# Paired hi/lo operands for the attention-value and GLA products, with a new SBUF budget

A Trainium2 kernel in Tile, reviewed for correctness before it was run.

## The reference

~~~python
import math
import jax, jax.numpy as jnp
from jax import lax
import numpy as np
D_MODEL = 1024
BATCH = 1
SEQ = 256
DEPTH = 2
CHUNK = 64
Q_BLOCK = 128
EPS = 1e-6
GLA_HEADS = 4
GLA_DK = 64
GLA_DV = 128
GLA_RANK = 16
GLA_TAU = 16.0
DSA_HEADS = 4
DSA_HD = 128
IDX_HEADS = 8
IDX_HD = 64
TOPK_MAX = 256
DIFF_HEADS = 4
DIFF_HD = 64
BR_W = 512
N_BRANCH = 3
SIZES = [
    GLA_HEADS * GLA_DK, GLA_HEADS * GLA_DK, GLA_HEADS * GLA_DV, GLA_RANK, BR_W,
    DSA_HEADS * DSA_HD, DSA_HEADS * DSA_HD, DSA_HEADS * DSA_HD,
    IDX_HEADS * IDX_HD, IDX_HD, IDX_HEADS, BR_W,
    DIFF_HEADS * 2 * DIFF_HD, DIFF_HEADS * 2 * DIFF_HD, DIFF_HEADS * 2 * DIFF_HD, BR_W,
    N_BRANCH * D_MODEL,
]
N_IN = int(sum(SIZES))
SPLIT_AT = [int(s) for s in np.cumsum(SIZES)[:-1]]
kernel_name = "hybrid_gla_dsa_diff_chunk_causal"
F32 = jnp.float32
def _rms(x, g=None):
    xf = x.astype(F32)
    y = xf * lax.rsqrt(jnp.mean(xf * xf, axis=-1, keepdims=True) + EPS)
    if g is not None:
        y = y * g.astype(F32)
    return y.astype(x.dtype)
def _chunk_visible(start, n_q, n_k):
    pos_q = start + jnp.arange(n_q)
    vis_end = (pos_q // CHUNK + 1) * CHUNK
    return jnp.arange(n_k)[None, :] < vis_end[:, None]
def _to_blocks(a, nb):
    return a.reshape((a.shape[0], nb, Q_BLOCK) + a.shape[2:]).swapaxes(0, 1)
def _gla(q, k, v, a_lr, wa2, ba, norm_g):
    B, T, _ = q.shape
    nc = T // CHUNK
    shp = (B, nc, CHUNK, GLA_HEADS)
    q = q.astype(F32).reshape(shp + (GLA_DK,)) * GLA_DK ** -0.5
    k = k.astype(F32).reshape(shp + (GLA_DK,))
    v = v.astype(F32).reshape(shp + (GLA_DV,))
    log_a = jax.nn.log_sigmoid((a_lr @ wa2 + ba).astype(F32)) / GLA_TAU
    log_a = log_a.reshape(shp + (GLA_DK,))
    cum = jnp.cumsum(log_a, axis=2)
    total = cum[:, :, -1]
    k_dec = k * jnp.exp(total[:, :, None] - cum)
    u = jnp.einsum('bnchk,bnchv->nbhkv', k_dec, v)
    decay = jnp.exp(total).transpose(1, 0, 2, 3)
    def step(S, inp):
        a, uc = inp
        S = a[..., None] * S + uc
        return S, S
    S0 = jnp.zeros((B, GLA_HEADS, GLA_DK, GLA_DV), F32)
    _, states = lax.scan(step, S0, (decay, u))
    o = jnp.einsum('bnchk,nbhkv->bnchv', q, states)
    o = _rms(o, norm_g)
    return o.reshape(B, T, GLA_HEADS * GLA_DV)
def _dsa(q, k, v, iq, ik, iw, qn_g, kn_g):
    B, T, _ = q.shape
    nb = T // Q_BLOCK
    topk = min(TOPK_MAX, T // 4)
    q = _rms(q.reshape(B, T, DSA_HEADS, DSA_HD), qn_g)
    k = _rms(k.reshape(B, T, DSA_HEADS, DSA_HD), kn_g)
    v = v.reshape(B, T, DSA_HEADS, DSA_HD)
    iq = iq.reshape(B, T, IDX_HEADS, IDX_HD)
    iw = iw.astype(F32) * IDX_HEADS ** -0.5
    starts = jnp.arange(nb) * Q_BLOCK
    def one(inp):
        qb, iqb, iwb, start = inp
        allowed = _chunk_visible(start, Q_BLOCK, T)
        dots = jnp.einsum('bqhd,bsd->bqhs', iqb, ik, preferred_element_type=F32) * IDX_HD ** -0.5
        score = jnp.einsum('bqhs,bqh->bqs', jax.nn.relu(dots), iwb)
        score = jnp.where(allowed[None], score, -jnp.inf)
        top_val, top_idx = lax.top_k(score, topk)
        valid = jnp.isfinite(top_val)
        k_sel = jax.vmap(lambda kk, ii: kk[ii])(k, top_idx)
        v_sel = jax.vmap(lambda vv, ii: vv[ii])(v, top_idx)
        logits = jnp.einsum('bqhd,bqshd->bhqs', qb, k_sel, preferred_element_type=F32) * DSA_HD ** -0.5
        logits = jnp.where(valid[:, None], logits, -jnp.inf)
        p = jax.nn.softmax(logits, axis=-1).astype(v.dtype)
        return jnp.einsum('bhqs,bqshd->bqhd', p, v_sel)
    out = lax.map(one, (_to_blocks(q, nb), _to_blocks(iq, nb), _to_blocks(iw, nb), starts))
    return out.swapaxes(0, 1).reshape(B, T, DSA_HEADS * DSA_HD)
def _diff(q, k, v, qn_g, kn_g, lq1, lk1, lq2, lk2, lambda_init):
    B, T, _ = q.shape
    nb = T // Q_BLOCK
    q = _rms(q.reshape(B, T, DIFF_HEADS, 2, DIFF_HD), qn_g)
    k = _rms(k.reshape(B, T, DIFF_HEADS, 2, DIFF_HD), kn_g)
    v = v.reshape(B, T, DIFF_HEADS, 2 * DIFF_HD)
    lam = (jnp.exp(jnp.sum(lq1.astype(F32) * lk1.astype(F32)))
           - jnp.exp(jnp.sum(lq2.astype(F32) * lk2.astype(F32))) + lambda_init)
    starts = jnp.arange(nb) * Q_BLOCK
    def one(inp):
        qb, start = inp
        allowed = _chunk_visible(start, Q_BLOCK, T)
        logits = jnp.einsum('bqhcd,bshcd->bhcqs', qb, k, preferred_element_type=F32) * DIFF_HD ** -0.5
        logits = jnp.where(allowed, logits, -jnp.inf)
        p = jax.nn.softmax(logits, axis=-1)
        attn = (p[:, :, 0] - lam * p[:, :, 1]).astype(v.dtype)
        return jnp.einsum('bhqs,bshd->bqhd', attn, v)
    out = lax.map(one, (_to_blocks(q, nb), starts)).swapaxes(0, 1)
    out = _rms(out) * (1.0 - lambda_init)
    return out.reshape(B, T, DIFF_HEADS * 2 * DIFF_HD)
def setup_inputs(seed: int = 0) -> dict:
    key = jax.random.key(seed)
    ks = jax.random.split(key, 16)
    nrm = jax.random.normal
    L = DEPTH
    return {
        "x": nrm(ks[0], (BATCH, SEQ, D_MODEL), F32),
        "norm_g": 1.0 + 0.02 * nrm(ks[1], (L, D_MODEL), F32),
        "w_in": nrm(ks[2], (L, D_MODEL, N_IN), F32) * D_MODEL ** -0.5,
        "gla_wa2": nrm(ks[3], (L, GLA_RANK, GLA_HEADS * GLA_DK), F32) * GLA_RANK ** -0.5,
        "gla_ba": 1.0 + 0.1 * nrm(ks[4], (L, GLA_HEADS * GLA_DK), F32),
        "gla_norm_g": 1.0 + 0.02 * nrm(ks[5], (L, GLA_DV), F32),
        "dsa_qn_g": 1.0 + 0.02 * nrm(ks[6], (L, DSA_HD), F32),
        "dsa_kn_g": 1.0 + 0.02 * nrm(ks[7], (L, DSA_HD), F32),
        "diff_qn_g": 1.0 + 0.02 * nrm(ks[8], (L, DIFF_HD), F32),
        "diff_kn_g": 1.0 + 0.02 * nrm(ks[9], (L, DIFF_HD), F32),
        "diff_lq1": 0.1 * nrm(ks[10], (L, DIFF_HD), F32),
        "diff_lk1": 0.1 * nrm(ks[11], (L, DIFF_HD), F32),
        "diff_lq2": 0.1 * nrm(ks[12], (L, DIFF_HD), F32),
        "diff_lk2": 0.1 * nrm(ks[13], (L, DIFF_HD), F32),
        "w_br": nrm(ks[14], (L, N_BRANCH, BR_W, D_MODEL), F32) * BR_W ** -0.5,
        "w_out": nrm(ks[15], (L, D_MODEL, D_MODEL), F32) * D_MODEL ** -0.5,
    }
def reference(x, norm_g, w_in, gla_wa2, gla_ba, gla_norm_g, dsa_qn_g, dsa_kn_g, diff_qn_g, diff_kn_g,
              diff_lq1, diff_lk1, diff_lq2, diff_lk2, w_br, w_out):
    B, T, _ = x.shape
    for l in range(DEPTH):
        h = _rms(x, norm_g[l])
        proj = h @ w_in[l]
        (gq, gk, gv, ga, gz, bq, bk, bv, iq, ik, iw, bz,
         cq, ck, cv, cz, gate) = jnp.split(proj, SPLIT_AT, axis=-1)
        lambda_init = 0.8 - 0.6 * math.exp(-0.3 * l)
        y_a = _gla(gq, gk, gv, ga, gla_wa2[l], gla_ba[l], gla_norm_g[l]).astype(x.dtype) * jax.nn.silu(gz)
        y_b = _dsa(bq, bk, bv, iq, ik, iw, dsa_qn_g[l], dsa_kn_g[l]) * jax.nn.silu(bz)
        y_c = _diff(cq, ck, cv, diff_qn_g[l], diff_kn_g[l], diff_lq1[l], diff_lk1[l],
                    diff_lq2[l], diff_lk2[l], lambda_init) * jax.nn.silu(cz)
        g = jax.nn.sigmoid(gate.reshape(B, T, N_BRANCH, D_MODEL))
        merged = (g[:, :, 0] * (y_a @ w_br[l, 0])
                  + g[:, :, 1] * (y_b @ w_br[l, 1])
                  + g[:, :, 2] * (y_c @ w_br[l, 2]))
        x = x + merged @ w_out[l]
    return x
_drawn_inputs = setup_inputs
def setup_inputs(seed=0):
    import zlib
    import numpy as np
    out = dict(_drawn_inputs(seed))
    spreads = {}
    factors = {'gla_norm_g': 5.429,
     'dsa_qn_g': 8.0,
     'dsa_kn_g': 8.0,
     'diff_qn_g': 6.161,
     'diff_kn_g': 6.248,
     'diff_lq1': 3.288,
     'diff_lk1': 4.727,
     'diff_lq2': 8.0,
     'diff_lk2': 8.0}
    for name, (base, spread) in spreads.items():
        noise = np.random.default_rng([zlib.crc32(name.encode()), seed]).standard_normal(out[name].shape)
        drawn = base * np.exp(spread * noise) if base else spread * noise
        out[name] = __import__('jax').numpy.asarray(drawn.astype(out[name].dtype))
    for name, factor in factors.items():
        out[name] = (out[name] * factor).astype(out[name].dtype)
    return out
~~~

## The kernel before

This version passed the check below.

~~~python
import math
from contextlib import ExitStack
import concourse.bass as bass
import concourse.tile as tile
from concourse import mybir
from concourse._compat import with_exitstack
F32 = mybir.dt.float32
F32R = mybir.dt.float32r
BF16 = mybir.dt.bfloat16
AF = mybir.ActivationFunctionType
OP = mybir.AluOpType
AX = mybir.AxisListType.X
PSUM = bass.MemoryType.PSUM
L, T, D, BR = 2, 256, 1024, 512
NB = 3
P = 128
NOSYNC = mybir.DependencyInfo(mybir.DependencyClass.NoSync, mybir.DependencyReason.DATA)
CH = 512
KD8 = D // P
EPS = 1e-6
SMALL = 104
TOPK = 64
HALVES = ((slice(0, 64), slice(64, 128)), (slice(64, 128), slice(0, 64)))
NEG = -1e30
MASKED = -3.0e38
TAKEN = -3.4028234e38
COL = dict(gq=0, gk=256, gv=512, ga=1024, gz=1040, bq=1552, bk=2064, bv=2576, iq=3088, ik=3600,
           iw=3664, bz=3672, cq=4184, ck=4696, cv=5208, cz=5720, gate=6232)
ORDER = ["bq", "cq", "ck", "gate2", "cz", "bk", "cv", "gq", "iq", "bv", "gv", "gz", "bz", "gate0", "gate3",
         "gate4", "br0", "gate5", "gate1", "br1", "out00", "out10", "out01", "out11"]
BRANCHES = (0, 2, 1)
UNIT, NUNIT = {}, 0
for _c in ORDER:
    UNIT[_c] = NUNIT
    NUNIT += 2 * NB if _c.startswith("br") else 2 if _c.startswith("out") else 4
def columns(*widths):
    at, res = 0, {}
    for name, w in widths:
        res[name] = (at, at + w)
        at += w
    return res, at
PK, NPK = columns(("ind", 2), ("qg", L), ("kg", L), ("dqg", L), ("dkg", L), ("glag", L * P))
PT, NPT = columns(("m0", P), ("m1", P), ("lam", L * 4 * 64))
HOLD = 3
MERGE_WAIT = 4
WARM = 10
AHEAD1 = 2
FIRST = 1
Y = dict(sm0=0, qk0=1, qk=3, dsa0=6, dec0=8, diff0=1, gla0=0, att0=3, top=1, blog=2, bpT=11, by=6, clog=4,
         cpT=2, cy=2, za=17, q2=5, st=27, go=9)
BUFS = dict(w2=6, kp=25, w4=6, ev=2, raw=5, wt=6, ahead=21)
@with_exitstack
def trunk(ctx: ExitStack, tc: tile.TileContext, x_in, units, wsmall, eye, pack, ptmp, wa2b, out):
    nc = tc.nc
    V, A, G, TE = nc.vector, nc.scalar, nc.gpsimd, nc.tensor
    cp = ctx.enter_context(tc.tile_pool(name="cp", bufs=1))
    wp = ctx.enter_context(tc.tile_pool(name="wp", bufs=1))
    sp = ctx.enter_context(tc.tile_pool(name="sp", bufs=1))
    pp = ctx.enter_context(tc.tile_pool(name="pp", bufs=4, space=PSUM))
    cnt = [0]
    def nm(s):
        cnt[0] += 1
        return f"{s}_{cnt[0]}"
    def w2(shape, dt=F32, n="w2"):
        return sp.tile(shape, dt, tag="w2", bufs=BUFS["w2"], name=nm(n))
    def ev(shape, dt=F32, n="ev"):
        return sp.tile(shape, dt, tag="ev", bufs=BUFS["ev"], name=nm(n))
    def kp(shape, dt=F32, n="kp"):
        return sp.tile(shape, dt, tag="kp", bufs=BUFS["kp"], name=nm(n))
    def w4(shape, dt=F32, n="w4"):
        return sp.tile(shape, dt, tag="w4", bufs=BUFS["w4"], name=nm(n))
    def tiny(w, n="t"):
        return sp.tile([P, w], F32, tag="tiny", bufs=24, name=nm(n))
    def pj(shape, n="pj"):
        return pp.tile(shape, F32, tag="pj", bufs=4, name=nm(n))
    def at(shape, n="at"):
        return pp.tile(shape, F32, tag="at", bufs=4, name=nm(n))
    half = cp.tile([P, 16], F32, name="half")
    warm = cp.tile([P, 16], F32, name="warm")
    hTh = cp.tile([P, KD8, T], F32R, name="hTh")
    hTl = cp.tile([P, KD8, T], F32R, name="hTl")
    x = cp.tile([P, 2, D], F32, name="x")
    HV = [slice(h * 512, h * 512 + 512) for h in range(2)]
    def xload(t):
        for h in HV:
            nc.sync.dma_start(x[:, t, h], x_in[t * P:(t + 1) * P, h])
    eyeg = cp.tile([P, P + L * KD8], F32, name="eyeg")
    ident, gT = eyeg[:, :P], eyeg[:, P:]
    pk = cp.tile([P, NPK], F32, name="pk")
    wah = cp.tile([P, L, 256], F32R, name="wah")
    wal = cp.tile([P, L, 256], F32R, name="wal")
    def pkc(name, a=0, b=None):
        s, e = PK[name]
        return pk[:, s + a:(e if b is None else s + b)]
    def ptc(pt, name, a=0, b=None):
        s, e = PT[name]
        return pt[:, s + a:(e if b is None else s + b)]
    class Stream:
        def __init__(self):
            self.made, self.splits, self.after = [], [], {}
        def hold(self, j, evac):
            if j < len(self.splits):
                for a, b in zip(self.splits[j], evac):
                    tc.add_manual_dep(a.ins, b.ins.name, NOSYNC, reason="order")
            else:
                self.after[j] = evac
        def need(self, i, ahead=None):
            ahead = BUFS["ahead"] if ahead is None else ahead
            while len(self.made) < min(L * NUNIT, i + 1 + ahead):
                j = len(self.made)
                raw = wp.tile([P, 1024], F32, tag="raw", bufs=BUFS["raw"], name=nm("raw"))
                nc.sync.dma_start(raw, units[j])
                hi = wp.tile([P, 1024], F32R, tag="whi", bufs=BUFS["wt"], name=nm("whi"))
                lo = wp.tile([P, 1024], F32R, tag="wlo", bufs=BUFS["wt"], name=nm("wlo"))
                self.splits.append((A.activation(hi, raw, AF.Copy), V.tensor_sub(lo, raw, hi.bitcast(F32))))
                if j in self.after:
                    self.hold(j, self.after[j])
                self.made.append((hi.rearrange("p (k n) -> p k n", k=2), lo.rearrange("p (k n) -> p k n", k=2)))
            return self.made[i]
    ws = Stream()
    class Flow:
        def __init__(self):
            self.tasks, self.done = [], set()
        def start(self, gen, wait, need=()):
            self.tasks.append([wait, set(need), gen])
        def pump(self):
            for task in list(self.tasks):
                if not task[1] <= self.done:
                    continue
                if task[0] > 0:
                    task[0] -= 1
                    continue
                try:
                    task[0] = next(task[2]) - 1
                except StopIteration:
                    self.tasks.remove(task)
        def until(self, marks):
            while not marks <= self.done:
                self.pump()
    flow = Flow()
    def mm3(ps, lh, ll, rh, rl, first, last):
        TE.matmul(ps, lh, rh, start=first, stop=False)
        TE.matmul(ps, lh, rl, start=False, stop=False)
        TE.matmul(ps, ll, rh, start=False, stop=last)
    def rstd(ss, n, dim):
        v, r = tiny(n, "v"), tiny(n, "r")
        G.tensor_scalar(v, ss, 1.0 / dim, EPS, op0=OP.mult, op1=OP.add)
        G.tensor_tensor(r, v, half[:, :n], op=OP.pow)
        return r
    def split(ps, shape, n, mk=None):
        mk = mk or w2
        hi, lo = mk(shape, F32R, n + "h"), mk(shape, F32R, n + "l")
        A.activation(hi, ps, AF.Copy)
        V.tensor_sub(lo, ps, hi.bitcast(F32))
        return hi, lo
    ss = [cp.tile([P, 2], F32, name=f"ss{t}") for t in range(2)]
    def sumsq(t, hf):
        junk = w2([P, 512], BF16, "junk")
        A.activation(junk, x[:, t, HV[hf]], AF.Square, scale=1.0 / math.sqrt(D), accum_out=ss[t][:, hf:hf + 1])
    def norm_in(l, t):
        v, r = tiny(1, "v"), tiny(1, "r")
        V.scalar_tensor_tensor(v, ss[t][:, 0:1], EPS, ss[t][:, 1:2], op0=OP.add, op1=OP.add)
        G.tensor_tensor(r, v, half[:, :1], op=OP.pow)
        tt = slice(t * P, t * P + P)
        for hf in range(2):
            h = w2([P, 512], F32, "h")
            V.tensor_scalar_mul(h, x[:, t, HV[hf]], r)
            ps = at([P, 4, P], "hps")
            for j in range(4):
                TE.transpose(ps[:, j], h[:, j * P:(j + 1) * P], ident)
            for j in range(4):
                k = 4 * hf + j
                g = gT[:, l * KD8 + k:l * KD8 + k + 1]
                e = (A.activation(hTh[:, k, tt], ps[:, j], AF.Copy, scale=g),
                     V.scalar_tensor_tensor(hTl[:, k, tt], ps[:, j], g, hTh[:, k, tt].bitcast(F32),
                                            op0=OP.mult, op1=OP.subtract))
        if t == 0:
            ws.hold(l * NUNIT + HOLD, e)
    def project(jobs):
        for ps, lhs, u, r, nk, ts in jobs:
            for i in r:
                wh, wl = ws.need(u + i)
                for kk in range(2):
                    k = 2 * i + kk
                    for t in ts:
                        mm3(ps[t], *lhs(k, t), wh[:, kk], wl[:, kk], k == 0, k == nk - 1)
                    flow.pump()
    def hT(k, t):
        return hTh[:, k, t * P:(t + 1) * P], hTl[:, k, t * P:(t + 1) * P]
    def accs(c):
        return [pj([P, CH], c) for _ in range(2)]
    def proj(c, base, nu=4, lhs=hT, u=None):
        ps = accs(c)
        project([(ps, lhs, base + UNIT[c] if u is None else u, range(nu), 2 * nu, (0, 1))])
        return ps
    def proj_first(base):
        p0, p1 = accs(ORDER[0]), accs(ORDER[1])
        u0, u1 = base + UNIT[ORDER[0]], base + UNIT[ORDER[1]]
        project([(p0, hT, u0, range(4), KD8, (0,)), (p1, hT, u1, range(AHEAD1), KD8, (0,)),
                 (p0, hT, u0, range(4), KD8, (1,))])
        yield p0
        project([(p1, hT, u1, range(AHEAD1), KD8, (1,)), (p1, hT, u1, range(AHEAD1, 4), KD8, (0, 1))])
        yield p1
    def headnorm(ps, nh, dh):
        sq = ev([P, CH], F32, "sq")
        A.activation(sq, ps, AF.Square)
        ss = tiny(nh, "ss")
        V.tensor_reduce(ss, sq.rearrange("p (h d) -> p h d", h=nh), axis=AX, op=OP.add)
        r = rstd(ss, nh, dh)
        n = ev([P, CH], F32, "qn")
        V.tensor_tensor(n.rearrange("p (h d) -> p h d", h=nh), ps.rearrange("p (h d) -> p h d", h=nh),
                        r.unsqueeze(2).to_broadcast([P, nh, dh]), op=OP.mult)
        return n
    def transposed(n):
        ps = at([P, 4, P], "qkT")
        for b in range(4):
            TE.transpose(ps[:, b], n[:, b * P:(b + 1) * P], ident)
        return ps
    def qkT(n, gain, hi, lo):
        ps = transposed(n)
        A.activation(hi, ps, AF.Copy, scale=gain)
        V.scalar_tensor_tensor(lo, ps, gain, hi.bitcast(F32), op0=OP.mult, op1=OP.subtract)
    def silu2(ps, n):
        th = ev([P, CH], F32, "th")
        A.activation(th, ps, AF.Tanh, scale=0.5)
        o = kp([P, CH], F32, n)
        V.scalar_tensor_tensor(o, th, 1.0, ps, op0=OP.add, op1=OP.mult)
        return o
    def yT(y):
        ps = at([P, 4, P], "yT")
        for b in range(4):
            TE.transpose(ps[:, b], y[:, b * P:(b + 1) * P], ident)
        return [[a[:, k] for k in range(4)] for a in split(ps, [P, 4, P], "yT", kp)]
    m01 = cp.tile([P, 2, P], F32R, name="m01")
    negi = cp.tile([P, P], BF16, name="negi")
    rowsb = cp.tile([P, P], BF16, name="rowsb")
    colsb = cp.tile([P, T], BF16, name="colsb")
    gains = cp.tile([P, 2 * L], F32, name="gains")
    nlam = cp.tile([P, L], F32, name="nlam")
    def constants():
        nc.sync.dma_start(pk, pack)
        pt = w4([P, NPT], F32, "pt")
        nc.sync.dma_start(pt, ptmp)
        wa = w2([P, L, 256], F32, "wa")
        nc.sync.dma_start(wa, wa2b)
        A.activation(wah, wa, AF.Copy)
        V.tensor_sub(wal, wa, wah.bitcast(F32))
        A.activation(m01[:, 0], ptc(pt, "m0"), AF.Copy)
        A.activation(m01[:, 1], ptc(pt, "m1"), AF.Copy)
        A.activation(negi, ident, AF.Copy, scale=NEG)
        G.memset(rowsb[:, :64], 1.0)
        G.memset(rowsb[:, 64:], 0.0)
        G.memset(colsb[:, :T - 64], 0.0)
        G.memset(colsb[:, T - 64:], NEG)
        V.tensor_scalar_mul(gains[:, :L], pkc("qg"), 1.0 / math.sqrt(128.0))
        V.tensor_scalar_mul(gains[:, L:], pkc("dqg"), 0.125)
        for l in range(L):
            li = 0.8 - 0.6 * math.exp(-0.3 * l)
            e = tiny(2, "lame")
            for i in range(2):
                pr = sp.tile([P, 64], F32, tag="lamp", bufs=2, name=nm("lamp"))
                s = tiny(1, "lams")
                V.tensor_mul(pr, ptc(pt, "lam", (l * 4 + 2 * i) * 64, (l * 4 + 2 * i + 1) * 64),
                             ptc(pt, "lam", (l * 4 + 2 * i + 1) * 64, (l * 4 + 2 * i + 2) * 64))
                V.tensor_reduce(s, pr, axis=AX, op=OP.add)
                A.activation(e[:, i:i + 1], s, AF.Exp)
            d = tiny(1, "lamd")
            V.tensor_sub(d, e[:, 1:2], e[:, 0:1])
            V.tensor_scalar_add(nlam[:, l:l + 1], d, -li)
    idle = w2([P, CH], BF16, "idle")
    V.memset(idle, 0.0)
    ps = pj([P, CH], "idle")
    for _ in range(WARM):
        TE.matmul(ps, idle[:, :P], idle, start=True, stop=True)
    G.memset(half, -0.5)
    A.activation(warm, half, AF.Tanh)
    xload(0)
    nc.sync.dma_start(eyeg, eye)
    for t in range(2):
        for h in range(2):
            sumsq(t, h)
        norm_in(0, t)
        if t == 0:
            ws.need(FIRST, 0)
            xload(1)
    for l in range(L):
        base = l * NUNIT
        li = 0.8 - 0.6 * math.exp(-0.3 * l)
        yTs = {}
        wsh = wp.tile([P, KD8 * SMALL], F32R, tag="wsh", bufs=1, name=nm("wsh"))
        wsl = wp.tile([P, KD8 * SMALL], F32R, tag="wsl", bufs=1, name=nm("wsl"))
        wsh3 = wsh.rearrange("p (k n) -> p k n", k=KD8)
        wsl3 = wsl.rearrange("p (k n) -> p k n", k=KD8)
        bqT = [(kp([P, 4, P], F32R, "bqh"), kp([P, 4, P], F32R, "bql")) for _ in range(2)]
        bkT = (w4([P, 4, T], F32R, "bkh"), w4([P, 4, T], F32R, "bkl"))
        tts = [slice(t * P, t * P + P) for t in range(2)]
        def cq_task(mark, ps, dst):
            n = headnorm(ps, 8, 64)
            yield Y["qk"]
            ps, gain = transposed(n), gains[:, L + l:L + l + 1]
            for c, (own, other) in enumerate(HALVES):
                A.activation(dst[c][own], ps[own], AF.Copy, scale=gain[own])
            for c, (own, other) in enumerate(HALVES):
                V.scalar_tensor_tensor(dst[c][other], ps[own], gain[own], dst[c][own].bitcast(F32),
                                       op0=OP.mult, op1=OP.subtract)
            flow.done.add(mark)
        def ck_task(mark, ps, tt):
            n = headnorm(ps, 8, 64)
            yield Y["qk"]
            ps, gain = transposed(n), pkc("dkg", l, l + 1)
            for c, (own, other) in enumerate(HALVES):
                A.activation(ckT[c][own, :, tt], ps[own], AF.Copy, scale=gain[own])
                V.scalar_tensor_tensor(ckT[2 + c][own, :, tt], ps[own], gain[own], ckT[c][own, :, tt].bitcast(F32),
                                       op0=OP.mult, op1=OP.subtract)
                A.activation(ckT[c][other, :, tt], ps[own], AF.Copy, scale=gain[own])
            flow.done.add(mark)
        def qk_task(mark, ps, nh, dh, gain, hi, lo):
            n = headnorm(ps, nh, dh)
            yield Y["qk"]
            qkT(n, gain, hi, lo)
            flow.done.add(mark)
        smT = (sp.tile([P, T], F32R, tag="smh", bufs=1, name=nm("smh")),
               sp.tile([P, T], F32R, tag="sml", bufs=1, name=nm("sml")))
        ikT = (sp.tile([P, T], F32R, tag="ikh", bufs=1, name=nm("ikh")),
               sp.tile([P, T], F32R, tag="ikl", bufs=1, name=nm("ikl")))
        iws = sp.tile([P, 2, 8], F32, tag="iws", bufs=2, name=nm("iws"))
        def load_small():
            wsr = w4([P, KD8 * SMALL], F32, "wsr")
            nc.sync.dma_start(wsr, wsmall[l])
            A.activation(wsh, wsr, AF.Copy)
            V.tensor_sub(wsl, wsr, wsh.bitcast(F32))
        def small_task():
            G.memset(smT[0][96:P].bitcast(F32), 1.0)
            G.memset(smT[1][96:P].bitcast(F32), 0.0)
            ps = at([SMALL, T], "small")
            for k in range(KD8):
                mm3(ps, wsh3[:, k], wsl3[:, k], hTh[:, k], hTl[:, k], k == 0, k == KD8 - 1)
            sm = w2([P, T], F32, "sm")
            A.activation(sm[:SMALL], ps, AF.Copy)
            A.activation(ikT[0][0:64], ps[0:64], AF.Copy)
            A.activation(ikT[0][64:P], ps[0:64], AF.Copy)
            V.tensor_sub(ikT[1][0:64], ps[0:64], ikT[0][0:64].bitcast(F32))
            A.activation(ikT[1][64:P], ikT[1][0:64].bitcast(F32), AF.Copy)
            A.activation(smT[0][:SMALL], ps, AF.Copy)
            V.tensor_sub(smT[1][:SMALL], ps, smT[0][:SMALL].bitcast(F32))
            yield 3
            tp = at([P, 2, SMALL], "iw")
            for t in range(2):
                TE.transpose(tp[:, t], sm[:SMALL, tts[t]], ident[:SMALL, :SMALL])
            V.tensor_scalar_mul(iws, tp[:, :, 96:104], 0.125 / math.sqrt(8.0))
            flow.done.add("iw")
        def project_T(c):
            for bp in range(2):
                ps = pj([P, 2, T], c)
                for j in range(2):
                    cb = slice((2 * bp + j) * P, (2 * bp + j + 1) * P)
                    for k in range(KD8):
                        wh, wl = ws.need(base + UNIT[c] + k // 2)
                        mm3(ps[:, j], wh[:, k % 2, cb], wl[:, k % 2, cb], hTh[:, k], hTl[:, k], k == 0, k == KD8 - 1)
                        if k % 4 == 3:
                            flow.pump()
                yield ps
        def split_iq(ps):
            even, odd = w2([P, 2, T], F32R, "iqe"), w2([P, 2, T], F32R, "iqo")
            A.activation(even[0:64], ps[0:64], AF.Copy)
            A.activation(odd[64:P], ps[64:P], AF.Copy)
            V.tensor_sub(even[64:P], ps[0:64], even[0:64].bitcast(F32))
            V.tensor_sub(odd[0:64], ps[64:P], odd[64:P].bitcast(F32))
            return even, odd
        def dsa_index(t):
            S = (t + 1) * P
            acc = sp.tile([P, T], F32, tag="acc", bufs=2, name=nm("acc"))
            first = True
            per = CH // S
            for half_ in range(2):
                for b0 in range(0, 4, per):
                    ps = at([P, per, S], "dots")
                    for j in range(per):
                        b = b0 + j
                        q = iqT[b // 2][half_]
                        TE.matmul(ps[:, j], q[:, b % 2, tts[t]], ikT[0][:, :S], start=True, stop=False)
                        TE.matmul(ps[:, j], q[:, b % 2, tts[t]], ikT[1][:, :S], start=False, stop=True)
                    rl = w2([P, per, S], F32, "relu")
                    A.activation(rl, ps, AF.Relu)
                    for j in range(per):
                        h = 2 * (b0 + j) + half_
                        w = iws[:, t, h:h + 1]
                        if first:
                            V.tensor_scalar(acc[:, :S], rl[:, j], w, 0.0, op0=OP.mult, op1=OP.add)
                        else:
                            V.scalar_tensor_tensor(acc[:, :S], rl[:, j], w, acc[:, :S], op0=OP.mult, op1=OP.add)
                        first = False
                    yield 1
            G.memset(acc[0:64, S - 64:S], MASKED)
            work = sp.tile([P, T], F32, tag="work", bufs=2, name=nm("work"))
            src = acc
            for r in range(TOPK // 8):
                m8 = tiny(8, "m8")
                V.max(m8, src[:, :S])
                V.match_replace(work[:, :S], m8, src[:, :S], TAKEN)
                src = work
                yield Y["top"]
            ns = sp.tile([P, T], BF16, tag="ns", bufs=2, name=nm("ns"))
            nf = sp.tile([P, T], BF16, tag="nf", bufs=1, name=nm("nf"))
            V.tensor_tensor(ns[:, :S], work[:, :S], acc[:, :S], op=OP.is_equal)
            V.tensor_scalar(nf[:, :S], acc[:, :S], 0.0, 0.0, op0=OP.mult, op1=OP.not_equal)
            V.tensor_max(ns[:, :S], ns[:, :S], nf[:, :S])
            G.memset(ns[0:64, S - 64:S], 1.0)
            notsel[t] = ns
        def softmax_rows(ps, j, S, p, negm, sums, i):
            A.activation(p, ps[:, j], AF.Exp, bias=negm[:, i:i + 1], accum_out=sums[:, i:i + 1])
        def av(pT, vs, t):
            o = at([P, 4, P], "av")
            for h in range(4):
                hs = slice(h * P, h * P + P)
                for s in range(t + 1):
                    mm3(o[:, h], *pT[h][s], vs[s][0][:, hs], vs[s][1][:, hs], s == 0, s == t)
            return o
        def transposed_probs(pt, h0, per, t, pT):
            ps = at([P, per, t + 1, P], "pT")
            for j in range(per):
                for s in range(t + 1):
                    TE.transpose(ps[:, j, s], pt[:, j, s * P:(s + 1) * P], ident)
            hi, lo = split(ps, [P, per, t + 1, P], "pT")
            for j in range(per):
                pT[h0 + j] = [(hi[:, j, s], lo[:, j, s]) for s in range(t + 1)]
        def dsa_attend(t):
            S = (t + 1) * P
            per = CH // S
            sums, negm = tiny(4, "sums"), tiny(4, "negm")
            pT, prob = {}, {}
            for h0 in range(0, 4, per):
                ps = at([P, per, S], "blog")
                TE.matmul(ps, negi, notsel[t][:, :S].unsqueeze(1).to_broadcast([P, per, S]), start=True, stop=False)
                for j in range(per):
                    mm3(ps[:, j], bqT[t][0][:, h0 + j], bqT[t][1][:, h0 + j], bkT[0][:, h0 + j, :S],
                        bkT[1][:, h0 + j, :S], False, j == per - 1)
                V.tensor_reduce(negm[:, h0:h0 + per], ps, axis=AX, op=OP.max, negate=True)
                prob[h0] = w2([P, per, S], F32, "bp")
                for j in range(per):
                    softmax_rows(ps, j, S, prob[h0][:, j], negm, sums, h0 + j)
                yield 1
            rs = tiny(4, "rs")
            V.reciprocal(rs, sums)
            for h in range(4):
                p = prob[h // per * per][:, h % per]
                V.tensor_scalar_mul(p, p, rs[:, h:h + 1])
            yield Y["blog"]
            for h0 in range(0, 4, per):
                ps = at([P, per, t + 1, P], "pT")
                for j in range(per):
                    for s in range(t + 1):
                        TE.transpose(ps[:, j, s], prob[h0][:, j, s * P:(s + 1) * P], ident)
                hh = slice(h0, h0 + per)
                for s in range(t + 1):
                    hi, lo = (a[:, hh, tts[t]] if s == 0 else a[:, hh] for a in bpT[s])
                    A.activation(hi, ps[:, :, s], AF.Copy)
                    V.tensor_sub(lo, ps[:, :, s], hi.bitcast(F32))
                yield 1
            flow.done.add(f"bp{t}")
        def dsa_out():
            his, los = [], []
            for hp in range(2):
                o = at([P, 2, T], "av")
                for j in range(2):
                    h = 2 * hp + j
                    hs = slice(h * P, h * P + P)
                    v = [(a[:, hs] for a in val["bv"][s]) for s in range(2)]
                    mm3(o[:, j], *v[0], *(a[:, h] for a in bpT[0]), True, False)
                    mm3(o[:, j, P:], *v[1], *(a[:, h] for a in bpT[1]), False, True)
                y = w2([P, CH], F32, "yb")
                V.scalar_tensor_tensor(y, o.rearrange("p j t -> p (j t)"), 0.5, val["bz"][hp], op0=OP.mult, op1=OP.mult)
                hi, lo = split(y, [P, CH], "yb", kp)
                his.append(hi.rearrange("p (j t) -> p j t", j=2))
                los.append(lo.rearrange("p (j t) -> p j t", j=2))
                yield 1
            for t in range(2):
                yTs[1, t] = [[a[h // 2][:, h % 2, tts[t]] for h in range(4)] for a in (his, los)]
                flow.done.add(f"y1{t}")
        def dsa_task():
            flow.start(dsa_out(), Y["by"], {"bp0", "bp1", "bv", "bz"})
            yield from dsa_index(0)
            flow.start(dsa_attend(0), Y["att0"], {"bq0", "bk0"})
            yield from dsa_index(1)
            flow.start(dsa_attend(1), Y["att0"], {"bq1", "bk0", "bk1"})
        def diff_task(t):
            S = (t + 1) * P
            per = CH // S
            sums, negm = tiny(8, "sums"), tiny(8, "negm")
            ratio, c1 = tiny(4, "ratio"), tiny(4, "c1")
            pT, prob = {}, {}
            for h0 in range(0, 4, per):
                for c in range(2):
                    i0 = c * 4 + h0
                    ps = at([P, per, S], "clog")
                    TE.matmul(ps, rowsb, colsb[:, T - S:].unsqueeze(1).to_broadcast([P, per, S]),
                              start=True, stop=False)
                    for j in range(per):
                        h = h0 + j
                        q = cqT[t][c]
                        TE.matmul(ps[:, j], q[:, h], ckT[c][:, h, :S], start=False, stop=False)
                        TE.matmul(ps[:, j], q[:, h], ckT[2 + c][:, h, :S], start=False, stop=j == per - 1)
                    V.tensor_reduce(negm[:, i0:i0 + per], ps, axis=AX, op=OP.max, negate=True)
                    p = w2([P, per, S], F32, "cp")
                    for j in range(per):
                        softmax_rows(ps, j, S, p[:, j], negm, sums, i0 + j)
                    prob[h0, c] = p
                    yield 1
                hh = slice(h0, h0 + per)
                r2 = tiny(4, "r2")
                V.reciprocal(r2[:, :per], sums[:, 4 + h0:4 + h0 + per])
                V.scalar_tensor_tensor(ratio[:, hh], r2[:, :per], nlam[:, l:l + 1], sums[:, hh],
                                       op0=OP.mult, op1=OP.mult)
                V.reciprocal(c1[:, hh], sums[:, hh])
                for j in range(per):
                    V.scalar_tensor_tensor(prob[h0, 0][:, j], prob[h0, 1][:, j], ratio[:, h0 + j:h0 + j + 1],
                                           prob[h0, 0][:, j], op0=OP.mult, op1=OP.add)
            yield Y["clog"]
            for h0 in range(0, 4, per):
                transposed_probs(prob[h0, 0], h0, per, t, pT)
                yield 1
            yield Y["cpT"]
            o = av(pT, val["cv"], t)
            ss = tiny(4, "ss")
            junk = w2([P, CH], F32, "junk")
            for h in range(4):
                A.activation(junk[:, h * P:(h + 1) * P], o[:, h], AF.Square, scale=c1[:, h:h + 1],
                             accum_out=ss[:, h:h + 1])
            r = rstd(ss, 4, 128)
            f = tiny(4, "f")
            V.scalar_tensor_tensor(f, r, 0.5 * (1.0 - li), c1, op0=OP.mult, op1=OP.mult)
            y = w2([P, CH], F32, "yc")
            for h in range(4):
                hs = slice(h * P, h * P + P)
                V.scalar_tensor_tensor(y[:, hs], o[:, h], f[:, h:h + 1], val["cz"][t][:, hs], op0=OP.mult, op1=OP.mult)
            yield Y["cy"]
            yTs[2, t] = yT(y)
            flow.done.add(f"y2{t}")
        Es, kd, q2T = [], [], []
        decay = tiny(4, "decay")
        def decay_task():
            za = at([P, 2, 256], "za")
            for t in range(2):
                mm3(za[:, t], smT[0][:, tts[t]], smT[1][:, tts[t]], wah[:, l], wal[:, l], True, True)
            ab = w2([P, 2, 256], F32, "ab")
            A.activation(ab, za, AF.Abs)
            A.activation(ab, ab, AF.Exp, scale=-1.0)
            A.activation(ab, ab, AF.Ln, bias=1.0)
            la = w2([P, 2, 256], F32, "la")
            V.scalar_tensor_tensor(la, za, 0.0, ab, op0=OP.min, op1=OP.subtract)
            lah, lal = split(la, [P, 2, 256], "la")
            yield Y["za"]
            dec = at([P, 4], "dec")
            for h in range(4):
                for c in range(2):
                    TE.matmul(dec[c * 64:c * 64 + 64, h:h + 1], la[:, 1, h * 64:h * 64 + 64],
                              pkc("ind", c, c + 1), start=True, stop=True)
            A.activation(decay, dec, AF.Exp, scale=1.0 / 16.0)
            for t in range(2):
                Dp = at([P, 2, 256], "D")
                for c in range(2):
                    TE.matmul(Dp[:, c], m01[:, c], lah[:, t], start=True, stop=False)
                    TE.matmul(Dp[:, c], m01[:, c], lal[:, t], start=False, stop=True)
                E = kp([P, 2, 256], F32, "E")
                G.memset(E[64:P, 0], 0.0)
                A.activation(E[0:64, 0], Dp[0:64, 0], AF.Exp, scale=1.0 / 16.0)
                A.activation(E[:, 1], Dp[:, 1], AF.Exp, scale=1.0 / 16.0)
                Es.append(E)
                yield 1
            flow.done.add("dec")
        def gqk_task(ps_):
            q2s = []
            for t, ps in enumerate(ps_):
                q2 = w2([P, 4, 2, 64], F32, "q2")
                G.memset(q2[0:64, :, 1], 0.0)
                G.memset(q2[64:P, :, 0], 0.0)
                A.activation(q2[0:64, :, 0], ps[0:64, 0:256].rearrange("p (h d) -> p h d", h=4), AF.Copy)
                A.activation(q2[64:P, :, 1], ps[64:P, 0:256].rearrange("p (h d) -> p h d", h=4), AF.Copy)
                kf = w2([P, 4, 2, 64], F32, "kf")
                for c in range(2):
                    V.tensor_mul(kf[:, :, c], ps[:, 256:512].rearrange("p (h d) -> p h d", h=4),
                                 Es[t][:, c].rearrange("p (h d) -> p h d", h=4))
                kd.append(split(kf, [P, 4, 2, 64], "kd", kp))
                q2s.append(q2)
            yield Y["q2"]
            for t in range(2):
                qps = at([P, 4, P], "q2T")
                for h in range(4):
                    TE.transpose(qps[:, h], q2s[t][:, h].rearrange("p c d -> p (c d)"), ident)
                q2T.append(split(qps, [P, 4, P], "q2T", kp))
                yield 1
            flow.done.add("gq")
        def gla_task():
            carry = None
            S, o = [], []
            for t in range(2):
                sps = at([P, 4, P], "state")
                for h in range(4):
                    lh = kd[t][0][:, h].rearrange("p c d -> p (c d)")
                    ll = kd[t][1][:, h].rearrange("p c d -> p (c d)")
                    hs = slice(h * P, h * P + P)
                    mm3(sps[:, h], lh, ll, val["gv"][t][0][:, hs], val["gv"][t][1][:, hs], True, True)
                if t == 0:
                    carry = w2([P, 4, P], F32, "carry")
                    A.activation(carry[0:64], sps[64:P], AF.Copy)
                    A.activation(carry[64:P], sps[64:P], AF.Copy)
                    S.append(split(sps, [P, 4, P], "S"))
                else:
                    sd = w2([P, 4, P], F32, "sd")
                    V.tensor_tensor(sd, carry, decay.unsqueeze(2).to_broadcast([P, 4, P]), op=OP.mult)
                    V.tensor_tensor(sd, sps, sd, op=OP.add)
                    S.append(split(sd, [P, 4, P], "S"))
                yield 1
            ys = []
            for t in range(2):
                yield 1
                o = at([P, 4, P], "go")
                for h in range(4):
                    mm3(o[:, h], q2T[t][0][:, h], q2T[t][1][:, h], S[t][0][:, h], S[t][1][:, h], True, True)
                ss = tiny(4, "ss")
                junk = w2([P, CH], F32, "junk")
                for h in range(4):
                    A.activation(junk[:, h * P:(h + 1) * P], o[:, h], AF.Square, scale=0.125, accum_out=ss[:, h:h + 1])
                r = rstd(ss, 4, 128)
                f = tiny(4, "f")
                V.tensor_scalar_mul(f, r, 0.125 * 0.5)
                y = w2([P, CH], F32, "ya")
                for h in range(4):
                    hs = slice(h * P, h * P + P)
                    V.scalar_tensor_tensor(y[:, hs], o[:, h], f[:, h:h + 1], val["gz"][t][:, hs], op0=OP.mult, op1=OP.mult)
                ys.append(y)
            for t in range(2):
                yield Y["go"]
                yTs[0, t] = yT(ys[t])
                flow.done.add(f"y0{t}")
        notsel, val, th, mT = {}, {}, {}, {}
        bpT = [[w4([P, 4, T], F32R, "bpT") for _ in range(2)], [w2([P, 4, P], F32R, "bpT") for _ in range(2)]]
        flow.done.clear()
        cqT = [[kp([P, 4, P], F32R, "cq") for _ in range(2)] for _ in range(2)]
        ckT = [w4([P, 4, T], F32R, "ck") for _ in range(4)]
        for c, (own, other) in enumerate(HALVES):
            G.memset(ckT[2 + c][other].bitcast(F32), 0.0)
        heads = {
            "bq": (4, 128, gains[:, l:l + 1], bqT),
            "bk": (4, 128, pkc("kg", l, l + 1), [[a[:, :, tt] for a in bkT] for tt in tts]),
        }
        def merge_task(n, m):
            for t in range(2):
                ps = at([P, 4, P], "mT")
                for k in range(4):
                    TE.transpose(ps[:, k], m[t][:, k * P:(k + 1) * P], ident)
                hi, lo = kp([P, 4, P], F32R, "mTh"), kp([P, 4, P], F32R, "mTl")
                A.activation(hi, ps, AF.Copy, scale=0.5)
                V.scalar_tensor_tensor(lo, ps, 0.5, hi.bitcast(F32), op0=OP.mult, op1=OP.subtract)
                mT[n, t] = (hi, lo)
                yield 1
        def branches(n):
            m = [kp([P, CH], F32, "m") for _ in range(2)]
            for i, b in enumerate(BRANCHES):
                flow.until({f"y{b}{t}" for t in range(2)})
                pb = proj(f"br{n}", base, 2, lambda k, t: (yTs[b, t][0][k], yTs[b, t][1][k]),
                          base + UNIT[f"br{n}"] + 2 * i)
                for t in range(2):
                    g = th.pop((2 * b + n, t))
                    if i == 0:
                        V.scalar_tensor_tensor(m[t], g, 1.0, pb[t], op0=OP.add, op1=OP.mult)
                    else:
                        V.scalar_tensor_tensor(g, g, 1.0, pb[t], op0=OP.add, op1=OP.mult)
                        V.tensor_add(m[t], m[t], g)
            flow.start(merge_task(n, m), MERGE_WAIT)
        flow.start(dsa_task(), Y["dsa0"], {"iq", "iw"})
        flow.start(decay_task(), Y["dec0"], {"iw"})
        for t in range(2):
            flow.start(diff_task(t), Y["diff0"], {"cq0", "cq1", "ck0", "ck1", "cv", "cz"})
        flow.start(gla_task(), Y["gla0"], {"gq", "gv", "gz"})
        firsts = proj_first(base)
        for c in ORDER:
            if c.startswith("out"):
                break
            if c.startswith("br"):
                branches(int(c[2]))
                continue
            if c == "bz":
                val[c] = [silu2(ps.rearrange("p j t -> p (j t)"), c) for ps in project_T(c)]
                flow.done.add(c)
                continue
            if c == "iq":
                iqT = [split_iq(ps) for ps in project_T(c)]
                flow.done.add(c)
                continue
            ps_ = next(firsts) if c in ORDER[:2] else proj(c, base)
            if c == "bq":
                load_small()
                if l == 0:
                    constants()
                flow.start(small_task(), Y["sm0"])
            if c in heads:
                nh, dh, gain, dst = heads[c]
                for t in range(2):
                    flow.start(qk_task(f"{c}{t}", ps_[t], nh, dh, gain, *dst[t]), Y["qk0"])
            elif c == "cq":
                for t in range(2):
                    flow.start(cq_task(f"{c}{t}", ps_[t], cqT[t]), Y["qk0"])
            elif c == "ck":
                for t in range(2):
                    flow.start(ck_task(f"{c}{t}", ps_[t], tts[t]), Y["qk0"])
            elif c == "gq":
                flow.start(gqk_task(ps_), 0, {"dec"})
            elif c.startswith("gate"):
                for t in range(2):
                    th[int(c[4]), t] = kp([P, CH], F32, "gate")
                    A.activation(th[int(c[4]), t], ps_[t], AF.Tanh, scale=0.5)
            elif c[1] == "v":
                val[c] = [split(ps, [P, CH], c, kp) for ps in ps_]
                flow.done.add(c)
            else:
                val[c] = [silu2(ps, c) for ps in ps_]
                if c == "gz":
                    for g in val[c]:
                        g3 = g.rearrange("p (h d) -> p h d", h=4)
                        G.tensor_tensor(g3, g3, pkc("glag", l * P, l * P + P).unsqueeze(1).to_broadcast([P, 4, P]),
                                        op=OP.mult)
                flow.done.add(c)
        po = {(n, t): pj([P, CH], "out") for n in range(2) for t in range(2)}
        po_end = at([P, 256], "out") if l + 1 == L else None
        for h, n, t in ((0, 0, 0), (0, 0, 1), (0, 1, 0), (0, 1, 1), (1, 0, 0), (1, 1, 0), (1, 0, 1), (1, 1, 1)):
            cols = [(po[n, t], slice(0, CH))]
            if (l, n, t) == (L - 1, 1, 1):
                cols = [(po[n, t][:, :256], slice(0, 256)), (po_end, slice(256, CH))]
            for ps, c in cols:
                for k in range(4):
                    wh, wl = ws.need(base + UNIT[f"out{n}{h}"] + k // 2)
                    hi, lo = mT[h, t]
                    mm3(ps, hi[:, k], lo[:, k], wh[:, k % 2, c], wl[:, k % 2, c],
                        h == 0 and k == 0, h == 1 and k == 3)
                    if k % 2:
                        flow.pump()
                if h == 0:
                    continue
                xc = x[:, t, n * CH + c.start:n * CH + c.stop]
                V.tensor_add(xc, ps, xc)
                if l + 1 == L:
                    nc.sync.dma_start(out[t * P:(t + 1) * P, n * CH + c.start:n * CH + c.stop], xc)
                else:
                    sumsq(t, n)
                    if n == 1:
                        norm_in(l + 1, t)
def _lay_out(inputs):
    import numpy as np
    g = {k: np.asarray(v) for k, v in inputs.items()}
    w_in, w_br, w_out = g["w_in"], g["w_br"], g["w_out"]
    f = w_in.dtype
    def unit(w):
        n, m = w.shape
        return w.reshape(2, P, m).transpose(1, 0, 2).reshape(P, 2 * m)
    units = np.empty((L * NUNIT, P, 1024), f)
    small = np.empty((L, P, KD8 * SMALL), f)
    i = 0
    for l in range(L):
        for name in ORDER:
            n = int(name[-1]) if name[-1].isdigit() else 0
            if name.startswith("br"):
                parts = [w_br[l, b, h * 256:h * 256 + 256, n * CH:n * CH + CH] for b in BRANCHES for h in range(2)]
            elif name.startswith("out"):
                n, h0 = int(name[3]), 512 * int(name[4])
                parts = [w_out[l, h0 + h * 256:h0 + h * 256 + 256, n * CH:n * CH + CH] for h in range(2)]
            else:
                c = COL["gate"] + CH * n if name.startswith("gate") else COL[name]
                parts = [w_in[l, h * 256:h * 256 + 256, c:c + CH] for h in range(4)]
            for p in parts:
                units[i] = unit(p)
                i += 1
        s = np.concatenate([w_in[l, :, COL["ik"]:COL["ik"] + 64], w_in[l, :, COL["ga"]:COL["ga"] + 16],
                            np.zeros((D, 16), f), w_in[l, :, COL["iw"]:COL["iw"] + 8]], axis=1)
        small[l] = s.reshape(KD8, P, SMALL).transpose(1, 0, 2).reshape(P, KD8 * SMALL)
    pack, ptmp = np.zeros((P, NPK), f), np.zeros((P, NPT), f)
    def put(name, a):
        dst, (s, e) = (pack, PK[name]) if name in PK else (ptmp, PT[name])
        dst[:, s:e] = a
    r = np.arange(P)
    put("m0", ((r[None, :] < r[:, None]) & (r[:, None] < 64)).astype(f))
    put("m1", (r[None, :] < r[:, None]).astype(f))
    put("ind", np.stack([(r < 64), r >= 0], axis=1).astype(f))
    put("qg", g["dsa_qn_g"].T)
    put("kg", g["dsa_kn_g"].T)
    put("dqg", np.concatenate([g["diff_qn_g"].T] * 2, axis=0))
    put("dkg", np.concatenate([g["diff_kn_g"].T] * 2, axis=0))
    put("glag", np.broadcast_to(g["gla_norm_g"].reshape(1, L * P), (P, L * P)))
    lam = np.stack([g["diff_lq1"], g["diff_lk1"], g["diff_lq2"], g["diff_lk2"]], axis=1)
    put("lam", np.broadcast_to(lam.reshape(1, L * 4 * 64), (P, L * 4 * 64)))
    eye = np.concatenate([np.eye(P, dtype=f), g["norm_g"].reshape(L * KD8, P).T], axis=1)
    wa2b = np.zeros((P, L, 256), f)
    wa2b[64:80] = g["gla_wa2"].transpose(1, 0, 2)
    wa2b[SMALL] = g["gla_ba"]
    return {"x": g["x"].reshape(T, D), "units": units, "wsmall": small, "eye": eye, "pack": pack, "ptmp": ptmp,
            "wa2b": np.ascontiguousarray(wa2b)}
def kernel(**inputs):
    import numpy as np
    import concourse.bacc as bacc
    from concourse.bass_utils import run_bass_kernel_spmd as run
    nc = bacc.Bacc("TRN2", target_bir_lowering=False, num_devices=1)
    arrays, args = {}, []
    for name, a in _lay_out(inputs).items():
        a = np.ascontiguousarray(a)
        arrays[f"in_{name}"] = a
        args.append(nc.dram_tensor(f"in_{name}", a.shape, mybir.dt.from_np(a.dtype), kind="ExternalInput").ap())
    out = nc.dram_tensor("out", (T, D), F32, kind="ExternalOutput").ap()
    with tile.TileContext(nc, schedule_with_timeline_sim=True) as tc:
        trunk(tc, *args, out)
    r = run(nc, [arrays], core_ids=[0])
    return r.results[0]["out"].reshape(1, T, D)
~~~

## The change

The differential-attention value product and the two GLA products used three float32r matmuls of 128 columns per head. The change stores the moving operand's high and low parts side by side in one `pair` tile. One 256-column matmul then forms hi×hi and hi×lo in two PSUM halves, a second adds lo×hi, and `both` sums the halves into SBUF. The `cv`, `gv` and state splits move from `kp` and `w2` to the new tag. `kp`, `raw` and `wt` shrink, and the DMA scratch is cut to make room.

~~~diff
--- before.py
+++ after.py
@@ -47,9 +47,9 @@
 AHEAD1 = 2
 FIRST = 1
 Y = dict(sm0=0, qk0=1, qk=3, dsa0=6, dec0=8, diff0=1, gla0=0, att0=3, top=1, blog=2, bpT=11, by=6, clog=4,
          cpT=2, cy=2, za=17, q2=5, st=27, go=9)
-BUFS = dict(w2=6, kp=25, w4=6, ev=2, raw=5, wt=6, ahead=21)
+BUFS = dict(w2=6, kp=21, pair=6, w4=6, ev=2, raw=4, wt=5, ahead=21)
 @with_exitstack
 def trunk(ctx: ExitStack, tc: tile.TileContext, x_in, units, wsmall, eye, pack, ptmp, wa2b, out):
     nc = tc.nc
     V, A, G, TE = nc.vector, nc.scalar, nc.gpsimd, nc.tensor
@@ -141,8 +141,26 @@
     def mm3(ps, lh, ll, rh, rl, first, last):
         TE.matmul(ps, lh, rh, start=first, stop=False)
         TE.matmul(ps, lh, rl, start=False, stop=False)
         TE.matmul(ps, ll, rh, start=False, stop=last)
+    def mm2(ps, lh, ll, r, first, last):
+        if not last or first:
+            TE.matmul(ps, lh, r, start=first, stop=False)
+        TE.matmul(ps[:, 0], ll, r[:, 0], start=False, stop=first and last)
+        if last and not first:
+            TE.matmul(ps, lh, r, start=False, stop=True)
+    def both(ps, o):
+        for i, p in enumerate(ps):
+            A.activation(o[:, 2 * i:2 * i + 2], p[:, :, 1], AF.Copy)
+            V.tensor_tensor(o[:, 2 * i:2 * i + 2], p[:, :, 0], o[:, 2 * i:2 * i + 2], op=OP.add)
+        return o
+    def pair(shape, n):
+        return sp.tile([P, 2] + shape, F32R, tag="pair", bufs=BUFS["pair"], name=nm(n))
+    def split2(ps, shape, n):
+        t = pair(shape, n)
+        A.activation(t[:, 0], ps, AF.Copy)
+        V.tensor_sub(t[:, 1], ps, t[:, 0].bitcast(F32))
+        return t
     def rstd(ss, n, dim):
         v, r = tiny(n, "v"), tiny(n, "r")
         G.tensor_scalar(v, ss, 1.0 / dim, EPS, op0=OP.mult, op1=OP.add)
         G.tensor_tensor(r, v, half[:, :n], op=OP.pow)
@@ -409,14 +427,13 @@
             notsel[t] = ns
         def softmax_rows(ps, j, S, p, negm, sums, i):
             A.activation(p, ps[:, j], AF.Exp, bias=negm[:, i:i + 1], accum_out=sums[:, i:i + 1])
         def av(pT, vs, t):
-            o = at([P, 4, P], "av")
+            ps = [at([P, 2, 2, P], "av") for _ in range(2)]
             for h in range(4):
-                hs = slice(h * P, h * P + P)
                 for s in range(t + 1):
-                    mm3(o[:, h], *pT[h][s], vs[s][0][:, hs], vs[s][1][:, hs], s == 0, s == t)
-            return o
+                    mm2(ps[h // 2][:, h % 2], *pT[h][s], vs[s][:, :, h * P:h * P + P], s == 0, s == t)
+            return both(ps, w2([P, 4, P], F32, "o"))
         def transposed_probs(pt, h0, per, t, pT):
             ps = at([P, per, t + 1, P], "pT")
             for j in range(per):
                 for s in range(t + 1):
@@ -593,31 +610,32 @@
         def gla_task():
             carry = None
             S, o = [], []
             for t in range(2):
-                sps = at([P, 4, P], "state")
+                ps = [at([P, 2, 2, P], "state") for _ in range(2)]
                 for h in range(4):
                     lh = kd[t][0][:, h].rearrange("p c d -> p (c d)")
                     ll = kd[t][1][:, h].rearrange("p c d -> p (c d)")
-                    hs = slice(h * P, h * P + P)
-                    mm3(sps[:, h], lh, ll, val["gv"][t][0][:, hs], val["gv"][t][1][:, hs], True, True)
+                    mm2(ps[h // 2][:, h % 2], lh, ll, val["gv"][t][:, :, h * P:h * P + P], True, True)
+                sps = both(ps, w2([P, 4, P], F32, "state"))
                 if t == 0:
                     carry = w2([P, 4, P], F32, "carry")
                     A.activation(carry[0:64], sps[64:P], AF.Copy)
                     A.activation(carry[64:P], sps[64:P], AF.Copy)
-                    S.append(split(sps, [P, 4, P], "S"))
+                    S.append(split2(sps, [4, P], "S"))
                 else:
                     sd = w2([P, 4, P], F32, "sd")
                     V.tensor_tensor(sd, carry, decay.unsqueeze(2).to_broadcast([P, 4, P]), op=OP.mult)
                     V.tensor_tensor(sd, sps, sd, op=OP.add)
-                    S.append(split(sd, [P, 4, P], "S"))
+                    S.append(split2(sd, [4, P], "S"))
                 yield 1
             ys = []
             for t in range(2):
                 yield 1
-                o = at([P, 4, P], "go")
+                ps = [at([P, 2, 2, P], "go") for _ in range(2)]
                 for h in range(4):
-                    mm3(o[:, h], q2T[t][0][:, h], q2T[t][1][:, h], S[t][0][:, h], S[t][1][:, h], True, True)
+                    mm2(ps[h // 2][:, h % 2], q2T[t][0][:, h], q2T[t][1][:, h], S[t][:, :, h], True, True)
+                o = both(ps, w2([P, 4, P], F32, "o"))
                 ss = tiny(4, "ss")
                 junk = w2([P, CH], F32, "junk")
                 for h in range(4):
                     A.activation(junk[:, h * P:(h + 1) * P], o[:, h], AF.Square, scale=0.125, accum_out=ss[:, h:h + 1])
@@ -710,9 +728,9 @@
                 for t in range(2):
                     th[int(c[4]), t] = kp([P, CH], F32, "gate")
                     A.activation(th[int(c[4]), t], ps_[t], AF.Tanh, scale=0.5)
             elif c[1] == "v":
-                val[c] = [split(ps, [P, CH], c, kp) for ps in ps_]
+                val[c] = [split(ps, [P, CH], c, kp) if c == "bv" else split2(ps, [CH], c) for ps in ps_]
                 flow.done.add(c)
             else:
                 val[c] = [silu2(ps, c) for ps in ps_]
                 if c == "gz":
@@ -797,9 +815,9 @@
 def kernel(**inputs):
     import numpy as np
     import concourse.bacc as bacc
     from concourse.bass_utils import run_bass_kernel_spmd as run
-    nc = bacc.Bacc("TRN2", target_bir_lowering=False, num_devices=1)
+    nc = bacc.Bacc("TRN2", target_bir_lowering=False, num_devices=1, dynamic_dma_scratch_size=256)
     arrays, args = {}, []
     for name, a in _lay_out(inputs).items():
         a = np.ascontiguousarray(a)
         arrays[f"in_{name}"] = a
~~~

## The check

The check is the build for the chip, then a run in the instruction-level simulator with its race detector on. The run must end, and the outputs must be finite and agree with the reference within bounds. The ways it can end:

A. it passes
B. a data race: two accesses to the same memory (SBUF, PSUM or DRAM) that nothing orders, a PSUM bank conflict among them
C. a semaphore race: a wait that different increments can meet, or an increment or clear that is not ordered with a wait and can change what the wait sees
D. deadlock or hang: instructions wait on each other for ever, whether the build finds the cycle, the simulator stops, or the run times out
E. NaN or inf turns up in an output or on the way
F. wrong values: finite, but they differ from the reference by more than the check allows
G. a read of memory that was never written or still holds another tile's data, or an access out of bounds
H. the build refuses the kernel: no space, an operand or instruction that the hardware rules do not allow, or a check of the builder such as low-precision accumulation
I. the chip stops the program with an error

## The review, before the run

**Arithmetic and PSUM bits.** In `mm2`, half 0 receives lh·r_hi + ll·r_hi and half 1 receives lh·r_lo, the same three products as `mm3`.
- With `first and last`, the wide matmul starts the group and the narrow one adds to columns whose bits are set.
- In the two-step case, s=0 starts wide; s=1 adds narrow, then wide with stop.
- Heads 0/1 and 2/3 share a bank. Each later start clears bits only after the earlier head's group is complete.
- Half 1 may never see a stop, but the old `dsa_out` also stopped on a sub-range and passed.

**Bank conflicts.** ACT reads `p[:, :, 1]` while the last narrow matmul writes half 0 of the same bank. Tile serialises same-bank accesses of two engines within a tensor, so ACT waits. DVE follows ACT through `o`, and its add has only one PSUM input.

**Shapes.** `[P,2,2,P]` F32 is exactly one bank. `val[..][:, :, h*P:h*P+P]` and `S[t][:, :, h]` are both `[P,2,128]`. `bv` keeps the tuple form that `dsa_out` unpacks. The `carry` copy from partitions 64 to 0 now reads SBUF, as the existing `ikT` copy does.

**`pair`, 6 slots.** Each layer writes cv×2, gv×2 and S×2, exactly six. The next layer's cv waits only on finished products.

**`at`, 4 slots.** `av`, state and `go` each take two and drain through `both`. Near the diff tasks, the worst set is the d1 transposed probabilities, two `av` tiles and the next transposition: four, all able to drain.

**`w2`, 6 slots.** The pump order is unchanged. The tight point is diff t=0's `av`. Two `q2` tiles and two d1 `pT` tiles stay held, with `o` plus `junk`, then `o` plus `y`: six. The remaining d1 probability tile leaves through its transpose. The second d1 `pT` pair then makes two `q2` and four `pT`: six again, once `yT` has read `y`. In `gla_task`, the state phase has at most `carry`, `state` and `sd` live, and `go` stays below six.

**`kp`, 21 slots.** Three places are tight.
- At `bv` the program-order count is 22: bq 4, gate2 2, kd 4, y2 4, q2T 4, bv 4. The t=0 `bqT` pair is freed by `dsa_attend(0)`'s logits, which need no later `kp` tile. `gz` then needs kd's release; the state matmuls need only kd and gv.
- At `br0`, 20 are live (four gates ×2, y 12). `m[0]` makes 21, and its instruction frees gate0 t=0 for `m[1]`.
- At `gate1` the count reaches 22: gate3 2, y 12, mT 4, gate5 2, gate1 2. The second gate1 tile waits for br1's branch-0 matmuls. Those write `pj` (three of four held), need no `kp` tile, and free four y0 tiles.

No cycle closes in any of them.

**`wt=5`.** `proj_first` touches bq units 0–3 and cq units 0–1, six in all, before reusing bq for t=1. The sixth split must wait for `p0[1]` with unit 0. `p0[1]` follows `p1[0]`'s first write in `pj` order, and that write uses the fifth unit, already resident. The scheduler can issue t=1 early. `ahead=21` already relies on such reordering. `project_T` and the output stage hold four units each.

**SBUF.** The old total is about 207.2 KiB per partition against about 208 usable. The change adds 24 and removes 8+4+8, giving about 211.2. It fits only if `dynamic_dma_scratch_size=256` is accepted and returns nearly 16 KiB. The Trainium skill's SBUF page describes that carveout as the SWDGE descriptor ring; every DMA here goes through `nc.sync`, so nothing uses it.

**Numerics.** Only fp32 summation order changes. `both` writes every element of `o` before it is read.

**Least trusted:** the scratch setting, then slot progress with `kp=21` and `wt=5`, both of which depend on reordering.

A 80%, B 1%, C 1%, D 8%, E 1%, F 3%, G 1%, H 4%, I 1%
Forecast: A.

## The result

The version passed the check.

## An earlier try

An earlier version of this change deadlocked:

~~~text
DeadlockException: Deadlock detected!
Tile m_603_2606 (needed by I-2646, InstTensorScalarPtr from kernel.py::681) is waiting for a slot of tag 'kp' of pool 'sp' (bufs=20); all of that tag's slots are held by gate_223_848, gate_224_850, gate_558_2399, gate_559_2401, gate_585_2524, gate_586_2526, gate_601_2602, gate_602_2604, yTh_370_1504, yTh_388_1607, yTh_552_2368, yTh_579_2495, yTl_371_1505, yTl_389_1608, yTl_553_2369, yTl_580_2496, ybh_573_2474, ybh_583_2514, ybl_574_2475, ybl_584_2515.
Tile gate1_651_2828 (needed by I-2836, InstMatmult from kernel.py::142) is waiting for a slot of tag 'pj' of pool 'pp' (bufs=4); all of that tag's slots are held by br0_605_2608, br0_606_2609, gate5_629_2732, gate5_630_2733.
Tile whi_576_2480 (needed by I-2482, InstActivation from kernel.py::115) is waiting for a slot of tag 'whi' of pool 'wp' (bufs=6); all of that tag's slots are held by whi_544_2314, whi_548_2338, whi_556_2383, whi_563_2407, whi_566_2425, whi_569_2443.
Tile raw_607_2610 (needed by I-2611, InstDMACopy from kernel.py::112) is waiting for a slot of tag 'raw' of pool 'wp' (bufs=5); all of that tag's slots are held by raw_575_2478, raw_589_2530, raw_592_2548, raw_595_2566, raw_598_2584.
[cut]
~~~

From that version to this one:

~~~diff
--- before.py
+++ after.py
@@ -48,7 +48,7 @@
 FIRST = 1
 Y = dict(sm0=0, qk0=1, qk=3, dsa0=6, dec0=8, diff0=1, gla0=0, att0=3, top=1, blog=2, bpT=11, by=6, clog=4,
          cpT=2, cy=2, za=17, q2=5, st=27, go=9)
-BUFS = dict(w2=6, kp=20, pair=6, w4=6, ev=2, raw=5, wt=6, ahead=21)
+BUFS = dict(w2=6, kp=21, pair=6, w4=6, ev=2, raw=4, wt=5, ahead=21)
 @with_exitstack
 def trunk(ctx: ExitStack, tc: tile.TileContext, x_in, units, wsmall, eye, pack, ptmp, wa2b, out):
     nc = tc.nc
@@ -143,8 +143,11 @@
         TE.matmul(ps, lh, rl, start=False, stop=False)
         TE.matmul(ps, ll, rh, start=False, stop=last)
     def mm2(ps, lh, ll, r, first, last):
-        TE.matmul(ps, lh, r, start=first, stop=last)
-        TE.matmul(ps[:, 0], ll, r[:, 0], start=False, stop=last)
+        if not last or first:
+            TE.matmul(ps, lh, r, start=first, stop=False)
+        TE.matmul(ps[:, 0], ll, r[:, 0], start=False, stop=first and last)
+        if last and not first:
+            TE.matmul(ps, lh, r, start=False, stop=True)
     def both(ps, o):
         for i, p in enumerate(ps):
             A.activation(o[:, 2 * i:2 * i + 2], p[:, :, 1], AF.Copy)
~~~

## Which parts matter

Each of these was run through the same check:

- the change without its part at lines 597 to 602 (from `sps = at([P, 4, P], "state")`) of the kernel before: was refused by the build ("AssertionError: matmul contraction dimension (K) mismatch: lhsT has 128, rhs has 2 /   line 379, in project_T: flow.pump() /   line 134, in pump: task[0] = next(task[2]) - 1")

## Why

**kp at `br0`: the earlier try decides it.** With kp=20 the first waiter is `m_603`, and its tag is held by eight `gate` tiles and twelve transposed y tiles. In code order the holders come first: gate2, gate0, gate3 and gate4 are evacuated before `branches` makes `m`.

The first write of `m[0]` is `V.scalar_tensor_tensor(m[t], g, 1.0, pb[t], op0=OP.add, op1=OP.mult)`, which is also the last reader of gate0 for t=0. That gate can be freed only by an instruction that itself needs a slot. The y tiles are read again by br1, so they cannot leave either. Twenty holders plus one makes 21 the least count here. With 21, `m[0]` gets its slot and the freed gate serves `m[1]`.

`gate1_651` comes later in code. It waits on `pj` tiles that include `br0_605` and `br0_606`, and those are drained only through `m`. The `whi` and `raw` waits concern prefetched units; the cut message does not say which.

**wt=5.** `proj_first` uses bq units 0–3 and cq units 0–1 before it returns to bq for t=1, so code order alone wants six resident units. Five work because the scheduler may issue the `p0[1]` products before `p1[0]` reaches cq unit 1. `p0[1]` is first written after `p1[0]`, whose first write needs only the fifth unit. With wt=4 that first write would wait for bq unit 0, which waits for `p0[1]`, which stands behind `p1[0]`: a cycle by this count (not run).

**Layout of `val["gv"]`.** `split2` returns one `[P, 2, 512]` tile where `split` returned a tuple. With the state part left out, `val["gv"][t][0]` takes partition 0 and the build reports K 128 against 2. Producer and consumers must therefore change together. `bv` keeps the tuple because `dsa_out` still unpacks it.

**PSUM bits.** Two heads share a bank of `at([P, 2, 2, P], "av")`. The loop over `h` is outside the loop over `s`, so head 0 is complete before head 1's `start` clears the bank's bits. With the loops exchanged, on a chip t=1's second step would overwrite head 0's first product (not run).

In `mm2` the wide matmul comes first whenever `first` holds, so the narrow one adds onto columns just written. Together they form the three products of `mm3`.

**`both`.** ACT copies half 1 to SBUF, then DVE adds half 0 to it. DVE has one PSUM operand, and the read of `o` orders it after ACT on that bank. The Trainium skill's page "PSUM — Partial Sum Buffer" says a second PSUM input to a VectorE instruction reads as zeros without an error. A single add with half 1 as its second input would then drop hi×lo on a chip (not run).

**SBUF.** Pair adds 24 KiB per partition; kp, raw and wt give back 20. By summing the tiles the kernel needs about 211 KiB, above the usual 208, so the smaller scratch appears necessary. The build without it was not run.

**Not settled.** The step from the failed try changed kp, raw, wt and `mm2` together. That try never left the build, so whether its `stop=last` on both matmuls would have failed is unknown. No run isolates raw=4, wt=5 or w2=6. For w2, only the passing build shows that the whole mix of tasks makes progress.

## On a chip

In the single-step case half 1 of each head never sees a stop; the Trainium skill's PSUM page says the last-matmul flag has no observable effect on trn2, so this should be harmless on a chip. That the reduced `dynamic_dma_scratch_size=256` is safe on a chip rests on the code, where every DMA is issued through `nc.sync`; no run shown tests it.

## The review in hindsight

The forecast was right. The deciding step was the kp count: "At `br0`, 20 are live (four gates ×2, y 12). `m[0]` makes 21, and its instruction frees gate0 t=0 for `m[1]`." The earlier deadlock lists exactly those twenty holders and that waiter. The wt argument also used the right fact, the order of first writes in `pj`.

The w2 account has a real gap. It counts "Two `q2` tiles and two d1 `pT` tiles" and, for `gla_task`, "at most `carry`, `state` and `sd` live". It leaves out the four w2 tiles that `split_iq` makes in two calls through `even, odd = w2([P, 2, T], F32R, "iqe"), w2([P, 2, T], F32R, "iqo")`, each of which stays until the dots of the second `dsa_index` call have read it. It also omits the relu tiles, the `bp` probabilities and the two w2 `bpT` tiles. Those belong to tasks that the same pump interleaves with the GLA work, and the first `split_iq` pair is made while the t=1 diff task is still open. The conclusion held, but that count did not establish it.

## What to carry to other kernels

When a slot count is cut, list the live tiles at the fullest point and add one for an output whose first write is also the last read of a holder; here 20 deadlocked and the next version, with 21, passed. Count a shared tag over every task that can be in flight, not only the task that was edited. When a value changes from a tuple of tiles to one tile, follow every index into it, since `[0]` then selects a partition. When two PSUM halves are to be summed on VectorE, move one to SBUF first.
